# A change to a kernel

A Trainium2 kernel in raw Bass. Each change is traced through the code before it is run; then its result is given, and at the end why.

## The inputs

From the reference program:

~~~python
D_MODEL = 1024
BATCH = 1
SEQ = 1024
DEPTH = 1
N_META = 16
D_CONV = D_MODEL
CONV_WIDTH = 31
HG_HEADS = 8
HG_DK = 128
HG_DV = D_MODEL // HG_HEADS
D_HK = HG_HEADS * HG_DK
D_HV = HG_HEADS * HG_DV
CHUNK = 64
EPS = 1e-6
SPLIT_SIZES = (D_CONV, D_CONV, D_CONV, D_HK, D_HK, D_HV, D_HV, D_MODEL, D_MODEL)
D_IN = D_CONV * 3 + D_HK * 2 + D_HV * 2 + D_MODEL * 2
_first_inputs = first_inputs
_narrow_inputs = first_inputs
LEFT_CHUNKS = 8
BAND = (LEFT_CHUNKS + 1) * CHUNK
ATT_HEAD_DIM = 64
ATT_HEADS = D_MODEL // 128
ATT_WIDTH = ATT_HEADS * ATT_HEAD_DIM
REL_CLIP = 128
CONV_CH = D_MODEL // 4
CONV_K = 3
SG_WIDTH = D_MODEL // 4
SG_GROUPS = 4
SG_GROUP_DIM = SG_WIDTH // SG_GROUPS
SG_BLOCK = 128
GROUP_DIM = 64
MIX_WIDTH = ATT_WIDTH + CONV_CH + SG_WIDTH
N_GROUPS = MIX_WIDTH // GROUP_DIM
IN_WIDTH = 3 * ATT_WIDTH + 3 * CONV_CH + 2 * SG_WIDTH
D_FF = 4 * D_MODEL
_first_inputs_2 = second_inputs
_narrow_inputs_2 = second_inputs
D_MIX = D_MODEL
OFF_Q = 0
def setup_inputs(seed=0):
    out = dict(first_inputs(seed))
    for name, value in second_inputs(seed + 1).items():
        if name != "x":
            out[name + "_2"] = value
    for name, value in third_inputs(seed + 2).items():
        if name != "x":
            out[name + "_3"] = value
    return out
def setup_inputs(seed=0):
    import zlib
    import numpy as np
    out = dict(_drawn_inputs(seed))
    spreads = {}
    factors = {'rel_bias_2': 2.765}
    for name, (base, spread) in spreads.items():
        noise = np.random.default_rng([zlib.crc32(name.encode()), seed]).standard_normal(out[name].shape)
        drawn = base * np.exp(spread * noise) if base else spread * noise
        out[name] = __import__('jax').numpy.asarray(drawn.astype(out[name].dtype))
    for name, factor in factors.items():
        out[name] = (out[name] * factor).astype(out[name].dtype)
    return out
~~~

## The kernel

This version passes the check below. Parts that the changes do not touch are left out, as marked.

~~~python
from contextlib import ExitStack
import numpy as np
import concourse.bass as bass
from concourse import mybir
F = mybir.dt.float32
FR = mybir.dt.float32r
I32 = mybir.dt.int32
ACT = mybir.ActivationFunctionType
ALU = mybir.AluOpType
AX = mybir.AxisListType.X
P = 128
D_MODEL = 1024
T = 1024
KT = 8
META = 16
TM = T + META
TAPS = 31
HIST = TAPS - 1
EPS = 1e-6
LN_EPS = 1e-5
HALVES = (64, 32, 16, 8, 4, 2, 1)
ALPHA = 2.0 ** 0.25
NEG = -1e30
BAND = 640
VECS = {}
# ... lines 26 to 32 left out
NVEC = _n
CONSTS = {}
# ... lines 35 to 40 left out
NCONST = _n
class Lane:
    def __init__(self, eng, sem):
        self.eng, self.sem, self.count, self.seen = eng, sem, 0, {}
    def after(self, *tokens):
        for t in tokens:
            if t is None:
                continue
            if isinstance(t, list):
                self.after(*t)
                continue
            sem, value = t
            if self.seen.get(id(sem), 0) < value:
                self.eng.wait_ge(sem, value)
                self.seen[id(sem)] = value
        return self.eng
    def mark(self, instruction):
        self.count += 1
        instruction.then_inc(self.sem, 1)
        return (self.sem, self.count)
class Port:
    def __init__(self, lane, sem):
        self.lane, self.sem, self.count = lane, sem, 0
    def start(self, out, in_, *tokens):
        if self.count:
            self.lane.after((self.sem, self.count))
        self.lane.after(*tokens)
        self.count += 16
        self.lane.eng.dma_start(out, in_).then_inc(self.sem, 16)
        return (self.sem, self.count)
class Slot:
    def __init__(self, ap):
        self.ap, self.free = ap, []
class Ring:
    def __init__(self, slots):
        self.slots, self.n = slots, 0
    def take(self):
        s = self.slots[self.n % len(self.slots)]
        self.n += 1
        return s
def program(nc, A, stage=99):
    ctx = ExitStack()
    def sem(name):
        return ctx.enter_context(nc.semaphore(name))
    PE = Lane(nc.tensor, sem("pe_done"))
    VE = Lane(nc.vector, sem("dve_done"))
    SE = Lane(nc.scalar, sem("act_done"))
    GP = Lane(nc.gpsimd, sem("pool_done"))
    SP = Lane(nc.sync, sem("sp_done"))
    def sb(name, shape, dt=F, scope=ctx):
        return scope.enter_context(nc.sbuf_tensor(name, shape, dt))
# ... lines 92 to 98 left out
    psum = ctx.enter_context(nc.psum_tensor("psum", [P, 8, 512], F))
    def V(name, i=0, n=1):
        return vec[:, VECS[name][0] + i:VECS[name][0] + i + n]
    def C(name, parts=P):
        a, w = CONSTS[name]
        return cst[0:parts, a:a + w]
    ident, ones = C("ident"), C("ones")
    selA8 = C("selA8").rearrange("p (h m) -> p h m", h=8)
    selB8 = C("selB8", 8).rearrange("p (h m) -> p h m", h=8)
    selA4 = C("selA4").rearrange("p (t m) -> p t m", t=4)
    selB4 = C("selB4", 8).rearrange("p (t m) -> p t m", t=4)
    pairs = Ring([Slot(psum[:, 0:2, :]), Slot(psum[:, 2:4, :])])
    small = Slot(psum[:, 4, :])
    aux = Ring([Slot(psum[:, 5, :]), Slot(psum[:, 6, :]), Slot(psum[:, 7, :])])
    load_port = Ring([Port(SP, sem(f"ld{i}")) for i in range(4)])
    store_port = Ring([Port(SP, sem(f"st{i}")) for i in range(4)])
    w_port = [Port(SP, sem(f"wt{i}")) for i in range(2)]
    stores = []
    def load(out, in_, *tokens):
        return load_port.take().start(out, in_, *tokens)
    def store(out, in_, *tokens):
        t = store_port.take().start(out, in_, *tokens)
        stores.append(t)
        return t
    def act(out, in_, func, *tokens, **kw):
        return SE.mark(SE.after(*tokens).activation(out, in_, func, **kw))
    def tt(out, a, b, op, *tokens, lane=None):
        lane = lane or VE
        return lane.mark(lane.after(*tokens).tensor_tensor(out, a, b, op))
    def ts(out, a, s1, s2, op0, op1, *tokens):
        if s2 is None:
            return VE.mark(VE.after(*tokens).tensor_scalar(out, a, s1, None, op0))
        return VE.mark(VE.after(*tokens).tensor_scalar(out, a, s1, s2, op0, op1))
    def stt(out, a, s, b, op0, op1, *tokens):
        return VE.mark(VE.after(*tokens).scalar_tensor_tensor(out, a, s, b, op0, op1))
    def copy(out, in_, *tokens):
        return VE.mark(VE.after(*tokens).tensor_copy(out, in_))
    def recip(out, in_, *tokens):
        return VE.mark(VE.after(*tokens).reciprocal(out, in_))
    def zero(out, value, *tokens):
        return VE.mark(VE.after(*tokens).memset(out, value))
    def fp(ap):
        return ap.bitcast(F)
    jobs = []
    def pump(n=1):
        for _ in range(n):
            if not jobs:
                return
            try:
                next(jobs[0])
            except StopIteration:
                jobs.pop(0)
    def drain_jobs():
        while jobs:
            pump()
    def finish(job):
        while job in jobs:
            pump()
    NSLAB = A["wts"].shape[0]
    raw_free = [[], []]
# ... lines 159 to 161 left out
    def w_fetch(i):
        if i < NSLAB and i not in raw_got:
            raw_got[i] = w_port[i % 2].start(raw[:, i % 2, :], A["wts"][i], raw_free[i % 2])
    def w_split(i):
        if i < NSLAB and i not in w_got:
            w_fetch(i)
            s = i % 2
            a = act(wh[:, s, :], raw[:, s, :], ACT.Copy, raw_got[i], w_free[s])
            b = tt(wl[:, s, :], raw[:, s, :], fp(wh[:, s, :]), ALU.subtract, a, w_free[s], lane=GP)
            raw_free[s] = [a, b]
            w_got[i] = [a, b]
    slab_no = [0]
    def next_slab():
        i = slab_no[0]
        slab_no[0] += 1
        w_split(i)
        w_fetch(i + 1)
        w_split(i + 1)
        w_fetch(i + 2)
        return i
    h_ready = [[] for _ in range(KT)]
    h_free = [[] for _ in range(KT)]
    def three(i, k):
        s = i % 2
        a, b = wh[:, s, k * 128:(k + 1) * 128], wl[:, s, k * 128:(k + 1) * 128]
        return a, b
    def gemm_fm(meta=False, last=False, src=None, ready=None, nk=KT, koff=0, slab=None, base=0):
        own = slab is None
        i = next_slab() if own else slab
        srch, srcl = src or (hh, hl)
        ready = h_ready if ready is None else ready
        off = META if src is None else 0
        pr = pairs.take()
        PE.after(w_got[i], pr.free)
        if meta:
            PE.after(small.free)
        frees = []
        for k in range(nk):
            PE.after(ready[k])
            a, b = three(i, k + base)
            n = 0
            for w, x in ((a, srch), (b, srch), (a, srcl)):
                first, final = k == 0 and n == 0, k == nk - 1 and n == 2
                for j in range(2):
                    ins = nc.tensor.matmul(pr.ap[:, j, :], w, x[:, k, off + j * 512:off + (j + 1) * 512],
                                           start=first, stop=final)
                if meta:
                    ins = nc.tensor.matmul(small.ap[:, 0:META], w, x[:, k, 0:META], start=first, stop=final)
                n += 1
            if last and k < nk - 1:
                frees.append([PE.mark(ins)])
            if k < nk - 1:
                pump()
        done = PE.mark(ins)
        frees.append([done])
        if own:
            w_free[i % 2] = [done]
        if last:
            for k in range(nk):
                h_free[k] = frees[k]
        pump()
        return pr, done, i
    def gemm_tm(meta=False, last=False):
        i = next_slab()
        pr = pairs.take()
        PE.after(w_got[i], pr.free, *h_ready)
        if meta:
            PE.after(small.free)
        tiles = [(pr.ap[:, t // 4, (t % 4) * 128:(t % 4) * 128 + 128], META + t * 128, 128) for t in range(8)]
        if meta:
            tiles.append((small.ap[0:META, 128:256], 0, META))
        for n, (out, c0, w) in enumerate(tiles):
            for k in range(KT):
                a, b = three(i, k)
                for q, (x, y) in enumerate(((hh, a), (hh, b), (hl, a))):
                    ins = nc.tensor.matmul(out, x[:, k, c0:c0 + w], y, start=(k == 0 and q == 0),
                                           stop=(k == KT - 1 and q == 2))
            if n < 8:
                pump()
        done = PE.mark(ins)
        w_free[i % 2] = [done]
        if last:
            for k in range(KT):
                h_free[k] = [done]
        return pr, done
    def put_h(k, src, *tokens, c0=META, n=T):
        a = act(hh[:, k, c0:c0 + n], src, ACT.Copy, *tokens, h_free[k])
        b = tt(hl[:, k, c0:c0 + n], src, fp(hh[:, k, c0:c0 + n]), ALU.subtract, a, *tokens)
        return [a, b]
    t_vec = load(vec[:, :], A["vec"])
    t_cst = load(cst[:, :], A["cst"])
    for ln in (PE, VE, SE, GP):
        ln.after(t_vec, t_cst)
    def flat(ap):
        return ap.rearrange("p a b -> p (a b)")
    O = B0 = sb("B0", [P, KT, T])
    s0 = ExitStack()
    X0 = sb("X0", [P, KT, TM], F, s0)
    sq0 = sb("sq0", [P, 2, TM], F, s0)
    R0 = sb("R0", [P, TM], F, s0)
    def sums(tiles, sqs, width, lhs=ones, square=True, rows=P, meta=False, tag=None):
        pr = pairs.take()
        PE.after(pr.free)
        if meta:
            PE.after(small.free)
        n = len(tiles)
        for t, (ap, toks) in enumerate(tiles):
            if square:
                q = sqs.take()
                a = act(q.ap[:, 0:width], ap, ACT.Square, toks, q.free)
                src = q.ap
            else:
                a, src = toks, ap
            PE.after(a)
            l = lhs(t) if callable(lhs) else lhs
            off = META if meta else 0
            for j in range(2):
                ins = nc.tensor.matmul(pr.ap[0:rows, j, :], l, src[:, off + j * 512:off + (j + 1) * 512],
                                       start=(t == 0), stop=(t == n - 1))
            if meta:
                ins = nc.tensor.matmul(small.ap[0:rows, 0:META], l, src[:, 0:META],
                                       start=(t == 0), stop=(t == n - 1))
            d = PE.mark(ins)
            if square:
                q.free = [d]
        return pr, d
    tx = [load(X0[:, k, :], A["xin"][k]) for k in range(KT)]
    sqr = Ring([Slot(sq0[:, i, :]) for i in range(2)])
    pr, d = sums([(X0[:, k, :], tx[k]) for k in range(KT)], sqr, TM, meta=True)
    a = act(R0[:, META:TM], flat(pr.ap), ACT.Sqrt, d, scale=1.0 / 1024, bias=EPS)
    b = act(R0[:, 0:META], small.ap[:, 0:META], ACT.Sqrt, d, scale=1.0 / 1024, bias=EPS)
    pr.free, small.free = [a], [b]
    r = recip(R0[:, :], R0[:, :], a, b)
    for k in range(KT):
        c = stt(X0[:, k, :], X0[:, k, :], V("norm_g", k), R0[:, :], ALU.mult, ALU.mult, r, tx[k], d)
# ... lines 297 to 313 left out
    lbv = sb("lbv", [P, 4, 8], F, s1)
    t_mask = load(flat(masks[:, :, :]), A["masks"], s0_done)
    z1 = zero(rmask[:, :], 1.0, s0_done)
    z2 = zero(rmask[:, META:TM].rearrange("p (c t) -> p c t", c=8)[:, :, 0:1], 0.0, z1)
    mx = tt(lbv[:, 0, :], V("lb0", 0, 8), V("lb1", 0, 8), ALU.max, s0_done)
    l0 = tt(lbv[:, 1, :], V("lb0", 0, 8), lbv[:, 0, :], ALU.subtract, mx)
    l1 = tt(lbv[:, 2, :], V("lb1", 0, 8), lbv[:, 0, :], ALU.subtract, mx)
    e0 = act(lbv[:, 1, :], lbv[:, 1, :], ACT.Exp, l0)
    e1 = act(lbv[:, 2, :], lbv[:, 2, :], ACT.Exp, l1)
    l2 = tt(lbv[:, 0, :], lbv[:, 1, :], lbv[:, 2, :], ALU.add, e0, e1)
    l3 = recip(lbv[:, 0, :], lbv[:, 0, :], l2)
    l4 = tt(lbv[:, 1, :], lbv[:, 1, :], lbv[:, 0, :], ALU.mult, l3)
    l5 = ts(lbv[:, 2, :], lbv[:, 1, :], -1.0, 1.0, ALU.mult, ALU.add, l4)
    lb_ready = [l4, l5]
    LB = lbv[:, 1, :]
    OML = lbv[:, 2, :]
    wk = Ring([Slot(work[:, i, :]) for i in range(4)])
    Aslot, kdslot, sslot = Slot(Ab), Slot(kdT), Slot(Sb)
    hd_free = [[], []]
    o_ready = [None] * 8
    A4 = lambda ap: ap.rearrange("p (c t) -> p c t", c=8)
    def half(ap, hs):
        v = ap.rearrange("p (n b) -> p n b", b=2 * hs)
        return v[:, :, 0:hs], v[:, :, hs:2 * hs]
    def hgrn(h, s, tf, tq, tv):
        f, kk, q, v = fb[:, s, :], kb[:, s, :], qb[:, s, :], vb[:, s, :]
        a = ts(f, f, OML[:, h:h + 1], LB[:, h:h + 1], ALU.mult, ALU.add, tf, lb_ready)
        tk = ts(kk, f, -1.0, 1.0, ALU.mult, ALU.add, a, hd_free[s])
        a = ts(f, f, 2.0 ** -63, None, ALU.max, None, a, tk)
        yield
        a = act(f, f, ACT.Ln, a)
        w = wk.take()
        cum = w.ap
        tb = VE.mark(VE.after(a, z2, w.free).tensor_tensor_scan(cum, rmask[:, :], f, 0.0, ALU.mult, ALU.add))
        tb = copy(f, cum, tb)
        w.free = [tb]
        yield
        bx, kx = f[:, META:TM], kk[:, META:TM]
        lastb = A4(bx)[:, :, 127:128]
        te1 = act(ebl[:, s, 0:1], f[:, META - 1:META], ACT.Exp, tb, hd_free[s])
        te2 = act(ebl[:, s, 1:9], lastb.rearrange("p c o -> p (c o)"), ACT.Exp, tb, hd_free[s])
        w = wk.take()
        c1 = tt(A4(w.ap[:, META:TM]), lastb.to_broadcast([P, 8, 128]), A4(bx), ALU.subtract, tb, w.free)
        c2 = tt(w.ap[:, 0:META], f[:, META - 1:META].to_broadcast([P, META]), f[:, 0:META], ALU.subtract,
                tb, w.free)
        e = act(w.ap, w.ap, ACT.Exp, c1, c2)
        kd = tt(w.ap, w.ap, kk, ALU.mult, e, tk)
        yield
        yield
        kfree = []
        for half_ in range(2):
            x = aux.take()
            PE.after(kd, x.free)
            for c in range(4):
                ins = nc.tensor.transpose(x.ap[:, c * 128:(c + 1) * 128],
                                          w.ap[:, META + (4 * half_ + c) * 128:META + (4 * half_ + c + 1) * 128],
                                          ident)
            d = PE.mark(ins)
            g = act(kdT[:, half_ * 512:(half_ + 1) * 512], x.ap, ACT.Copy, d, kdslot.free)
            x.free = [g]
            kfree.append(g)
            yield
        x = aux.take()
        PE.after(x.free)
        d = PE.mark(nc.tensor.transpose(x.ap[0:META, 0:128], w.ap[:, 0:META], ident))
        w.free = [d]
        gm = act(kdm[:, :], x.ap[0:META, 0:128], ACT.Copy, d, kdslot.free)
        x.free = [gm]
        yield
        x = aux.take()
        PE.after(x.free, gm, tv)
        d = PE.mark(nc.tensor.matmul(x.ap[:, 0:128], kdm[:, :], vm[:, s, :], start=True, stop=True))
        ss = copy(Sb[:, 0:128], x.ap[:, 0:128], d, sslot.free)
        x.free = [ss]
        yield
        for g in range(2):
            x = aux.take()
            PE.after(x.free, kfree[g])
            n = 4 if g == 0 else 3
            for c in range(4 * g, 4 * g + n):
                ins = nc.tensor.matmul(x.ap[:, (c % 4) * 128:(c % 4 + 1) * 128], kdT[:, c * 128:(c + 1) * 128],
# ... lines 395 to 402 left out
        kdslot.free = [d]
# ... lines 404 to 470 left out
        w2.free = [d]
        Aslot.free, sslot.free = [d], [d]
# ... lines 473 to 480 left out
        pr.free, small.free = [a], [b]
        tf = [a, b]
        pr, d, _ = gemm_fm()
        tq = act(qb[:, s, :], flat(pr.ap), ACT.Silu, d, hd_free[s])
        pr.free = [tq]
# ... lines 486 to 488 left out
        pr.free, small.free = [a], [b]
# ... lines 490 to 493 left out
    GR = nc.dram_tensor("keep_gr", [KT, P, T], F, kind="Internal").ap()
    GC = nc.dram_tensor("keep_gc", [KT, P, T], F, kind="Internal").ap()
    SZ = nc.dram_tensor("keep_sz", [KT, P, T], F, kind="Internal").ap()
    gr_kept, gc_kept, sz_kept = [None] * 8, [None] * 8, [None] * 8
    def gate_out(buf, dram, m, func):
        pr, d, _ = gemm_fm()
        a = act(buf.ap, flat(pr.ap), func, d, buf.free)
        pr.free = [a]
        t = store(dram[m], buf.ap, a)
        buf.free = [t]
        return t
    gbuf = Ring([Slot(qb[:, 0, :]), Slot(vb[:, 0, :])])
    for g in gbuf.slots:
        g.free = [hd_free[0]]
# ... lines 508 to 521 left out
        q.free = [s1_done]
    pr, d = sums([(O[:, h, :], [o_ready[h]]) for h in range(8)], tr, T, lhs=lambda h: selA8[:, h, :], rows=8)
    a = act(R8[:, :], flat(pr.ap[0:8, :, :]), ACT.Sqrt, d, s1_done, scale=1.0 / 128, bias=EPS)
    pr.free = [a]
# ... lines 526 to 530 left out
        q.free = [za, s1_done]
# ... lines 532 to 537 left out
        pr.free, small.free = [a], [b]
# ... lines 539 to 541 left out
        pr.free, small.free = [a2], [b2]
        t = tt(u.ap[:, HIST - META:], u.ap[:, HIST - META:], w.ap, ALU.mult, a, b, a2, b2)
        w.free = [t]
# ... lines 545 to 547 left out
        u.free = [c]
# ... lines 549 to 552 left out
        pr.free = [a]
# ... lines 554 to 561 left out
        q.free = [t]
        o_ready[m] = t
        sz_kept[m] = gate_out(tr.take(), SZ, m, ACT.Silu)
    def conv_norm():
# ... lines 566 to 593 left out
        R = sg[:, 0, 0:T]
        for j in range(2):
            a = act(R[:, j * 512:(j + 1) * 512], xs[j].ap, ACT.Sqrt, d, sgs[0].free, scale=1.0 / 1024, bias=EPS)
            xs[j].free = [a]
        r = recip(R, R, a)
        yield
        for k in range(8):
            q = tr.take()
            ld = load(q.ap, SZ[k], sz_kept[k], q.free)
            t = tt(Cb[:, k, :], Cb[:, k, :], R, ALU.mult, r, c_ready[k])
            a = act(Cb[:, k, :], Cb[:, k, :], ACT.Silu, t, scale=V("ln_g", k), bias=V("ln_b", k))
            t = tt(Cb[:, k, :], Cb[:, k, :], q.ap, ALU.mult, a, ld)
            q.free = [t]
            c_ready[k] = t
            yield
    jobs.append(conv_norm())
    gb = Ring([Slot(av[:, 0, 0:T]), Slot(av[:, 1, 0:T])])
    gb.slots[0].free, gb.slots[1].free = avs[0].free, avs[1].free
    for m in range(8):
        pr, d, _ = gemm_fm(last=(m == 7))
        buf = gb.take()
        a = act(buf.ap, flat(pr.ap), ACT.Sigmoid, d, buf.free)
        pr.free = [a]
        gc_kept[m] = store(GC[m], buf.ap, a)
        buf.free = [gc_kept[m]]
# ... lines 619 to 621 left out
    M = Cb
    m_ready = [None] * 8
    split_c = [list(t) for t in h_ready]
    gl = Ring([Slot(tmp[:, i, :]) for i in range(3)])
    for a_, b_ in zip(gl.slots, tr.slots):
        a_.free = b_.free
    def fetch(dram, m, kept):
        q = gl.take()
        return q, load(q.ap, dram[m], kept, q.free)
    nxt = fetch(GC, 0, gc_kept[0])
    for m in range(8):
# ... lines 633 to 637 left out
        pr.free, q.free = [t], [t]
# ... lines 639 to 649 left out
        pr.free = [t]
        t = tt(M[:, m, :], M[:, m, :], q.ap, ALU.add, t, m_ready[m])
        q.free = [t]
# ... lines 653 to 655 left out
    class Stats:
        def __init__(self, ring):
            self.banks = [aux.take(), aux.take()]
            self.ring, self.n, self.wait = ring, 0, None
        def add(self, ap, *tokens):
            q = self.ring.take()
            a = act(q.ap, ap, ACT.Square, q.free, *tokens)
            self.flush()
            self.wait = (q, a)
        def flush(self):
# ... lines 666 to 672 left out
            for j in range(2):
                ins = nc.tensor.matmul(self.banks[j].ap, ones, q.ap[:, j * 512:(j + 1) * 512],
                                       start=(self.n == 0), stop=(self.n == 7))
            self.d = PE.mark(ins)
            q.free = [self.d]
            self.n += 1
        def inverse_root(self, R, eps, *tokens):
            self.flush()
            out = []
            for j in range(2):
                r = R[:, j * 512:(j + 1) * 512]
                a = act(r, self.banks[j].ap, ACT.Sqrt, self.d, *tokens, scale=1.0 / 1024, bias=eps)
                self.banks[j].free = [a]
                out.append(recip(r, r, a))
            return out
    X = O
    x_ready = [None] * 8
    st = Stats(Ring([Slot(sg[:, i, 0:T]) for i in range(2)]))
    for q in st.ring.slots:
        q.free = [sgs[0].free, sgs[1].free, c_ready]
    def fetch_x(m):
        q = gl.take()
        return q, load(q.ap, A["xin"][m][:, META:TM], q.free)
    nxt = fetch_x(0)
    for m in range(8):
# ... lines 698 to 702 left out
        pr.free, q.free = [t], [t]
        x_ready[m] = t
        st.add(X[:, m, :], t)
    R = av[:, 0, 0:T]
    r = st.inverse_root(R, EPS, gc_kept)
    st = Stats(st.ring)
    for k in range(8):
        x_ready[k] = stt(X[:, k, :], X[:, k, :], V("final_g", k), R, ALU.mult, ALU.mult, r, x_ready[k])
        st.add(X[:, k, :], x_ready[k])
    if stage == 2:
        for k in range(8):
            store(A["dbg"][k], X[:, k, :], x_ready[k])
        SP.after(*stores)
        return
    XS = nc.dram_tensor("keep_x", [KT, P, T], F, kind="Internal").ap()
    R2 = av[:, 1, 0:T]
    r = st.inverse_root(R2, EPS, gc_kept)
    nr = Ring([Slot(sg[:, 0, 0:T]), Slot(sg[:, 1, 0:T])])
    for q, w in zip(nr.slots, st.ring.slots):
        q.free = w.free
    xs_kept = [None] * 8
    def normed(q, k, name, R, r):
        t = stt(q.ap, X[:, k, :], V(name, k), R, ALU.mult, ALU.mult, r, x_ready[k], q.free)
        h_ready[k] = put_h(k, q.ap, t)
        q.free = list(h_ready[k])
    for k in range(8):
        xs_kept[k] = store(XS[k], X[:, k, :], x_ready[k])
        normed(nr.take(), k, "mix_g", R2, r)
    old = [xs_kept, nr.slots[0].free, nr.slots[1].free, x_ready, r]
    s3.close()
    s2.close()
    aux.slots.append(small)
    s4 = ExitStack()
    qa = sb("qa", [P, 2, T], F, s4)
    ka = sb("ka", [P, 2, T], F, s4)
    va = sb("va", [P, 2, T], F, s4)
    oa = sb("oa", [P, 8, 128], F, s4)
    bias = sb("bias", [P, 2, BAND], F, s4)
    pp = sb("pp", [P, 3, BAND], F, s4)
    pt = sb("pt", [P, 2, BAND], F, s4)
    st2 = sb("st2", [P, 4, 8], F, s4)
    ss2 = sb("ss2", [P, 8], F, s4)
    osq = sb("osq", [P, 8, 64], F, s4)
    zb = sb("zb", [P, T + 2], F, s4)
    gt = sb("gt", [P, 2, T], F, s4)
    vg = sb("vg", [P, 8, 256], F, s4)
    sgw = sb("sgw", [P, 4, 128], F, s4)
    sgc = sb("sgc", [P, 3, 256], F, s4)
    bst = sb("bst", [P, 8, 6], F, s4)
    bag = sb("bag", [P, 8, 2], F, s4)
    R8b = qa[0:8, 0, :]
    MX = B0
    t_sgw = load(flat(sgw[:, :, :]), A["sgw"], old)
    t_sgc = load(flat(sgc[:, :, :]), A["sgc"], old)
    t_ws = tt(sgw[:, :, :], sgw[:, :, :], C("tri").rearrange("p (o t) -> p o t", o=1).to_broadcast([P, 4, 128]),
              ALU.mult, t_sgw)
    zz = zero(zb[:, 0:2], 0.0, old)
    bias_r = Ring([Slot(bias[:, i, :]) for i in range(2)])
    pp_r = Ring([Slot(pp[:, i, :]) for i in range(3)])
    pt_r = Ring([Slot(pt[:, i, :]) for i in range(2)])
    for q in bias_r.slots + pp_r.slots + pt_r.slots:
        q.free = [old]
    S = Slot(psum[:, 4:6, :])
    PT = Slot(psum[:, 6:8, :])
    S.free = [small.free, aux.slots[0].free]
    PT.free = [aux.slots[1].free, aux.slots[2].free]
    qkv_free = [[old], [old]]
    oa_free = [old]
    mx_ready = [None] * 8
    def attention(j, s, tq, tk, tv):
        nonlocal oa_free
        items = [(hh_, i) for hh_ in range(2) for i in range(8)]
        got = {}
        bt = {}
        tb = None
        for n in range(len(items) + 3):
            if n < len(items):
                hh_, i = items[n]
                if i == 0:
                    bq = bias_r.take()
                    bt[hh_] = (bq, load(bq.ap, A["bias"][2 * j + hh_], bq.free))
                bq, tb = bt[hh_]
                nk = min(BAND, 128 * (i + 1))
                k0 = 128 * (i + 1) - nk
                lo = 64 * hh_
                PE.after(S.free, tq, tk)
                sp = flat(S.ap)
                for a0 in range(0, nk, 512):
                    w_ = min(512, nk - a0)
                    ins = nc.tensor.matmul(sp[:, a0:a0 + w_], qa[lo:lo + 64, s, i * 128:(i + 1) * 128],
                                           ka[lo:lo + 64, s, k0 + a0:k0 + a0 + w_], start=True, stop=True)
                d = PE.mark(ins)
                p = pp_r.take()
                c = n % 4
                mx_, nm, rs, ri = (st2[:, c, z:z + 1] for z in range(4))
                t = VE.mark(VE.after(d, tb, p.free).tensor_tensor_reduce(
                    p.ap[:, 0:nk], sp[:, 0:nk], bq.ap[:, BAND - nk:BAND], 1.0, -3.0e38, ALU.add, ALU.max, mx_))
                S.free = [t]
                if i == 7:
                    bq.free = [t]
                t = ts(nm, mx_, -1.0, None, ALU.mult, None, t)
                e = act(p.ap[:, 0:nk], p.ap[:, 0:nk], ACT.Exp, t, bias=nm, accum_out=rs)
                t = recip(ri, rs, e)
                got[n] = [p, nk, k0, ri, e, t, hh_, i]
            m = n - 2
            if 0 <= m < len(items):
                p, nk, k0, ri, e, t, hh_, i = got[m]
                PE.after(PT.free, e)
                px = flat(PT.ap)
                for b_ in range(nk // 128):
                    ins = nc.tensor.transpose(px[:, b_ * 128:(b_ + 1) * 128], p.ap[:, b_ * 128:(b_ + 1) * 128], ident)
                d = PE.mark(ins)
                q = pt_r.take()
                ev = act(q.ap[:, 0:nk], px[:, 0:nk], ACT.Copy, d, q.free)
                p.free = [d]
                PT.free = [ev]
                got[m].append((q, ev))
            m = n - 3
            if 0 <= m < len(items):
                p, nk, k0, ri, e, t, hh_, i, (q, ev) = got.pop(m)
                out = flat(PT.ap)[:, 896:960]
                PE.after(ev, tv, PT.free)
                for b_ in range(nk // 128):
                    kt = k0 // 128 + b_
                    ins = nc.tensor.matmul(out, q.ap[:, b_ * 128:(b_ + 1) * 128],
                                           va[:, s, kt * 128 + 64 * hh_:kt * 128 + 64 * hh_ + 64],
                                           start=(b_ == 0), stop=(b_ == nk // 128 - 1))
                d = PE.mark(ins)
                q.free = [d]
                o = ts(oa[:, i, 64 * hh_:64 * hh_ + 64], out, ri, None, ALU.mult, None, d, t, oa_free)
                PT.free = [o, ev]
                if i == 7:
                    oh = oa[:, :, 64 * hh_:64 * hh_ + 64]
                    t = tt(osq[:, :, :], oh, oh, ALU.mult, o)
                    t = VE.mark(VE.after(t).tensor_reduce(ss2[:, :], osq[:, :, :], AX, ALU.add))
                    a = act(ss2[:, :], ss2[:, :], ACT.Sqrt, t, scale=1.0 / 64, bias=EPS)
                    t = recip(ss2[:, :], ss2[:, :], a)
                    tn = tt(oh, oh, ss2[:, :].rearrange("p (t o) -> p t o", o=1).to_broadcast([P, 8, 64]),
                            ALU.mult, t)
            yield
            if n % 2:
                yield
        qkv_free[s] = [d]
        yield
        PE.after(S.free, tn)
        sp = flat(S.ap)
        for i in range(8):
            ins = nc.tensor.transpose(sp[:, i * 128:(i + 1) * 128], oa[:, i, :], ident)
        d = PE.mark(ins)
        oa_free = [d]
        t = act(MX[:, j, :], sp, ACT.Copy, d, xs_kept[j], scale=V("gg2", j))
        S.free = [t]
        mx_ready[j] = t
    prev = None
    for j in range(4):
        s = j % 2
        pr, d, _ = gemm_fm()
        tq = act(qa[:, s, :], flat(pr.ap), ACT.Copy, d, qkv_free[s], scale=0.125)
        pr.free = [tq]
        pr, d, _ = gemm_fm()
        tk = act(ka[:, s, :], flat(pr.ap), ACT.Copy, d, qkv_free[s])
        pr.free = [tk]
        pr, d = gemm_tm()
        tv = act(va[:, s, :], flat(pr.ap), ACT.Copy, d, qkv_free[s])
        pr.free = [tv]
        if prev is not None:
            finish(prev)
        prev = attention(j, s, tq, tk, tv)
        jobs.append(prev)
    gr_ = Ring([Slot(gt[:, i, :]) for i in range(2)])
    for q in gr_.slots:
        q.free = [old]
    zfree = [zz]
    for m in range(2):
        pr, d, _ = gemm_fm()
        a = act(zb[:, 2:], flat(pr.ap), ACT.Copy, d, zfree)
        pr.free = [a]
        pr, d, _ = gemm_fm()
        z = tt(zb[:, 2:], zb[:, 2:], flat(pr.ap), ALU.mult, d, a)
        pr.free = [z]
        pr, d, _ = gemm_fm()
        q = gr_.take()
        b = act(q.ap, flat(pr.ap), ACT.Copy, d, q.free)
        pr.free = [b]
        y = MX[:, 4 + m, :]
        c = ts(y, zb[:, 0:T], V("cw2", m), None, ALU.mult, None, z, xs_kept[4 + m])
        for w_ in (1, 2):
            c = stt(y, zb[:, w_:w_ + T], V("cw2", 2 * w_ + m), y, ALU.mult, ALU.add, c)
        zfree = [c]
        c = tt(y, y, q.ap, ALU.mult, c, b)
        q.free = [c]
        mx_ready[4 + m] = c
    for m in range(2):
        pr, d, _ = gemm_fm()
        a = act(MX[:, 6 + m, :], flat(pr.ap), ACT.Gelu, d, xs_kept[6 + m])
        pr.free = [a]
        mx_ready[6 + m] = a
    for m in range(2):
        pr, d = gemm_tm(last=(m == 1))
        a = act(vg[:, :, 128 * m:128 * (m + 1)], flat(pr.ap).rearrange("p (t c) -> p t c", t=8), ACT.Gelu, d, old)
        pr.free = [a]
    for i in range(8):
        t = VE.mark(VE.after(a, old).bn_stats(bst[:, i, :], vg[:, i, :]))
    for i in range(8):
        t2 = VE.mark(VE.after(t).bn_aggr(bag[:, i, :], bst[:, i, :]))
    b = act(bag[:, :, 1:2], bag[:, :, 1:2], ACT.Sqrt, t2, scale=1.0, bias=EPS)
    r = recip(bag[:, :, 1:2], bag[:, :, 1:2], b)
    for i in range(8):
        t = ts(vg[:, i, :], vg[:, i, :], bag[:, i, 0:1], bag[:, i, 1:2], ALU.subtract, ALU.mult, r)
    t = tt(vg[:, :, :], vg[:, :, :], sgc[:, 0:1, :].to_broadcast([P, 8, 256]), ALU.mult, t, t_sgc)
    tvg = tt(vg[:, :, :], vg[:, :, :], sgc[:, 1:2, :].to_broadcast([P, 8, 256]), ALU.add, t)
    finish(prev)
    aux2 = Ring([Slot(psum[:, i, :]) for i in range(4, 8)])
    for n, q in enumerate(aux2.slots):
        q.free = [S.free if n < 2 else PT.free]
    for m in range(2):
        for g in range(2):
            x = aux2.take()
            PE.after(x.free, tvg, t_ws)
            for b_ in range(4):
                for w_ in range(2):
                    ins = nc.tensor.matmul(x.ap[64 * w_:64 * w_ + 64, b_ * 128:(b_ + 1) * 128],
                                           vg[:, 4 * g + b_, (2 * m + w_) * 64:(2 * m + w_ + 1) * 64],
                                           sgw[:, 2 * m + w_, :], start=True, stop=True)
            d = PE.mark(ins)
            q = gr_.take()
            u = q.ap[:, 0:512].rearrange("p (b t) -> p b t", b=4)
            t = tt(u, x.ap.rearrange("p (b t) -> p b t", b=4),
                   sgc[:, 2:3, m * 128:(m + 1) * 128].to_broadcast([P, 4, 128]), ALU.add, d, q.free, t_sgc)
            x.free = [t]
            y = MX[:, 6 + m, g * 512:(g + 1) * 512]
            t = tt(y, y, q.ap[:, 0:512], ALU.mult, t, mx_ready[6 + m])
            q.free = [t]
        mx_ready[6 + m] = t
    pr, d = sums([(MX[:, 4 + k, :], [mx_ready[4 + k]]) for k in range(4)], gr_, T,
                 lhs=lambda k: selA4[:, k, :], rows=8)
    a = act(R8b[:, :], flat(pr.ap[0:8, :, :]), ACT.Sqrt, d, qkv_free, scale=1.0 / 64, bias=EPS)
    pr.free = [a]
    r = recip(R8b[:, :], R8b[:, :], a)
    for k in range(4):
        for g in range(2):
            x = aux2.take()
            d = PE.mark(PE.after(x.free, r).matmul(x.ap, selB4[:, k, :], R8b[:, g * 512:(g + 1) * 512],
                                                   start=True, stop=True))
            y = MX[:, 4 + k, g * 512:(g + 1) * 512]
            t = stt(y, y, V("gg2", 4 + k), x.ap, ALU.mult, ALU.mult, d, mx_ready[4 + k])
            x.free = [t]
        mx_ready[4 + k] = t
    for k in range(8):
        h_ready[k] = put_h(k, MX[:, k, :], mx_ready[k])
    split_m = [list(t) for t in h_ready]
    mix_done = [tvg, d, t, mx_ready, split_m, qkv_free, oa_free]
    s4.close()
    aux = aux2
    s5 = ExitStack()
    hdh = sb("hdh", [P, 4, T], FR, s5)
# ... lines 959 to 961 left out
    mean5 = sb("mean5", [P, T], F, s5)[:, :]
    sqr = Ring([Slot(t5[:, i, :]) for i in range(3)])
    tr = Ring([Slot(t5[:, 3 + i, :]) for i in range(3)])
    for q in sqr.slots + tr.slots:
        q.free = [mix_done]
    hd_free4 = [[mix_done] for _ in range(4)]
    hd_ready = [None] * 4
    def fetch_xs(m):
        q = tr.take()
        return q, load(q.ap, XS[m], q.free)
    st = Stats(sqr)
    nxt = fetch_xs(0)
    for m in range(8):
# ... lines 975 to 979 left out
        pr.free, q.free = [t], [t]
        x_ready[m] = t
        st.add(X[:, m, :], t)
    r = st.inverse_root(R5, EPS, mix_done)
    for k in range(8):
        normed(tr.take(), k, "mlp_g2", R5, r)
    def mlp(after_last):
        for g in range(8):
            for k in range(4):
                pr, d, _ = gemm_fm(last=(g == 7 and k == 3))
                q = tr.take()
                a = act(q.ap, flat(pr.ap), ACT.Relu, d, q.free)
                pr.free = [a]
                t = tt(q.ap, q.ap, q.ap, ALU.mult, a)
                a = act(hdh[:, k, :], q.ap, ACT.Copy, t, hd_free4[k])
                b = tt(hdl[:, k, :], q.ap, fp(hdh[:, k, :]), ALU.subtract, a)
                q.free = [b]
                hd_ready[k] = [a, b]
            for m2 in range(4):
                i = next_slab()
                for w_ in range(2):
                    m = 2 * m2 + w_
                    pr, d, _ = gemm_fm(src=(hdh, hdl), ready=hd_ready, nk=4, slab=i, base=4 * w_)
                    x_ready[m] = tt(X[:, m, :], X[:, m, :], flat(pr.ap), ALU.add, d, x_ready[m], *h_ready)
                    pr.free = [x_ready[m]]
# ... lines 1005 to 1009 left out
    st = Stats(sqr)
    mlp(lambda m: st.add(X[:, m, :], x_ready[m]))
    r = st.inverse_root(R5, EPS, *h_ready)
    for k in range(8):
        x_ready[k] = stt(X[:, k, :], X[:, k, :], V("fin_g2", k), R5, ALU.mult, ALU.mult, r, x_ready[k])
# ... lines 1015 to 1022 left out
    split3 = [list(t) for t in h_ready]
    b2_done = [x_ready, split3, hd_free4, r, [q.free for q in tr.slots + sqr.slots]]
    s5.close()
    s6 = ExitStack()
# ... lines 1027 to 1045 left out
    Y = B0
    t_wp = load(flat(wp[:, :, :]), A["w_pool"], b2_done)
    z1 = zero(pre[:, :, 0:3], 0.0, b2_done)
    z2 = zero(v3[:, :, :, 128:129], 1.0, b2_done)
    z3 = zero(shf, 0.0, b2_done)
    z4 = zero(C3[:, 0, :], 0.0, b2_done)
    i_, f_, a_, u_, w_ = row[:, 0, :], row[:, 1, :], pb[0:4, 0, :], pb[0:4, 1, :], h3[0:4, :]
    pr, d, _ = gemm_fm()
    g1 = act(i_, flat(pr.ap[0:4, :, :]), ACT.Copy, d, b2_done)
    g2 = act(f_, flat(pr.ap[32:36, :, :]), ACT.Copy, d, b2_done)
    pr.free = [g1, g2]
    t = ts(i_, i_, V("b_i")[0:4, :], None, ALU.add, None, g1)
    ti = t
    t = ts(f_, f_, V("b_f")[0:4, :], None, ALU.add, None, g2)
    a = act(a_, f_, ACT.Abs, t)
    a = act(a_, a_, ACT.Exp, a, scale=-1.0)
    a = act(a_, a_, ACT.Ln, a, bias=1.0)
    t = ts(f_, f_, 0.0, None, ALU.min, None, t, a)
    t = tt(f_, f_, a_, ALU.subtract, t)
    t1 = zero(w_, 1.0, b2_done)
    t1 = zero(w_.rearrange("p (c t) -> p c t", c=8)[:, :, 0:1], 0.0, t1)
    ta = VE.mark(VE.after(t, t1).tensor_tensor_scan(a_, w_, f_, 0.0, ALU.mult, ALU.add))
# ... lines 1068 to 1086 left out
        ins = nc.tensor.transpose(x.ap[:, 64 + 4 * c:68 + 4 * c], w_[:, c * 128:(c + 1) * 128], ident[0:4, 0:4])
# ... lines 1088 to 1090 left out
    x.free = [t_eT]
# ... lines 1092 to 1095 left out
    y_ready = [None] * 8
    def conv4(src, dst, m, free, dfree, scale=None):
        c = ts(dst, src[:, 0:T], V("cw3", m), None, ALU.mult, None, *free, *dfree)
        for w in range(1, 4):
            c = stt(dst, src[:, w:w + T], V("cw3", 8 * w + m), dst, ALU.mult, ALU.add, c)
        a = act(dst, dst, ACT.Silu, c)
        return c, a
    def mlstm(h, s, tq, tk, tv, to):
        nonlocal Pm_free, kd_free, C_free, h3_free
        q, k, v, o = q3[:, s, :], k3[:, s, :], v3[:, s, :, :], o3[:, s, :]
# ... lines 1106 to 1215 left out
        tq = out[0]
        tk = ts(k3[:, s, :], k3[:, s, :], 128.0 ** -0.5, None, ALU.mult, None, out[1])
        pr, d = gemm_tm()
        tv = act(v3[:, s, :, 0:128], flat(pr.ap).rearrange("p (t c) -> p t c", t=8), ACT.Copy, d, hd3_free[s], z2)
        pr.free = [tv]
        pr, d, _ = gemm_fm()
        to = act(o3[:, s, :], flat(pr.ap), ACT.Sigmoid, d, hd3_free[s])
        pr.free = [to]
# ... lines 1224 to 1229 left out
        q.free = [t_uT, t_eT]
# ... lines 1231 to 1234 left out
        pr.free = [t0]
# ... lines 1236 to 1249 left out
        q.free = [t4, t5_]
# ... lines 1251 to 1276 left out
        q.free = [mix_done]
    hd_free4 = [[mix_done] for _ in range(4)]
    class Sums:
        def __init__(self):
            self.banks = [aux.take(), aux.take()]
            self.n = 0
        def add(self, ap, *tokens):
            if self.n == 0:
                PE.after(self.banks[0].free, self.banks[1].free)
            PE.after(*tokens)
            for j in range(2):
                ins = nc.tensor.matmul(self.banks[j].ap, ones, ap[:, j * 512:(j + 1) * 512],
                                       start=(self.n == 0), stop=(self.n == 7))
            self.n += 1
            self.d = PE.mark(ins)
# ... lines 1292 to 1315 left out
        pr.free, q.free = [x_ready[m]], [x_ready[m]]
# ... lines 1317 to 1320 left out
    def split_x(k):
        h_ready[k] = put_h(k, X[:, k, :], x_ready[k])
        x_ready[k] = ts(X[:, k, :], X[:, k, :], ALPHA, None, ALU.mult, None, h_ready[k])
# ... lines 1324 to 1326 left out
    def summed(m):
        pend.append(m)
        if len(pend) > 1:
            k = pend.pop(0)
            sm2.add(X[:, k, :], x_ready[k])
# ... lines 1332 to 1336 left out
    def cut(w, cols):
        return [w[:, c:c + 128].reshape(8, 128, 128).transpose(1, 0, 2).reshape(128, 1024) for c in cols]
    def mlp(up, down):
        out = []
        for g in range(8):
            out += cut(up, [512 * g + 128 * k for k in range(4)])
            d = down[512 * g:512 * (g + 1)].reshape(4, 128, 4, 2, 128).transpose(2, 1, 3, 0, 4)
            out += [d[m].reshape(128, 1024) for m in range(4)]
        return out
# ... lines 1346 to 1376 left out
    def put(name, a):
        c0, w = CONSTS[name]
        cst[:a.shape[0], c0:c0 + w] = a.reshape(a.shape[0], -1)
# ... lines 1380 to 1406 left out
    def put(name, a):
        c0, w = VECS[name]
        v[:, c0:c0 + w] = a.reshape(w, 128).T
# ... lines 1410 to 1437 left out
    bias = I["rel_bias_2"][0][:, rel]
# ... lines 1439 to 1455 left out
_INS = ("xin", "wts", "vec", "cst", "masks", "bias", "sgw", "sgc", "w_pool")
def kernel(**inputs):
# ... lines 1458 to 1461 left out
    arrays, A = {}, {}
    for name in _INS:
        a = np.ascontiguousarray(laid[name])
        arrays["in_" + name] = a
        A[name] = nc.dram_tensor("in_" + name, a.shape, F, kind="ExternalInput").ap()
    A["out"] = nc.dram_tensor("out_y", [KT, P, T], F, kind="ExternalOutput").ap()
# ... lines 1468 to 1472 left out
~~~

## The check

Each version is built for the chip and then run in the instruction-level simulator with its race detector on. The run must end, and the outputs must be finite and agree with the reference within bounds. A version can fail by a data race, a semaphore race, a deadlock, NaN or inf, wrong values, a read of memory that it has not written, or a refusal by the build. The simulator fills memory that was never written with NaN and refuses most reads of bytes that still belong to an earlier tile. The race detector takes semaphore waits and drains, with what follows from them, as order. Queue order serves between TensorE's matmuls and transposes, except in the row-tile case below; on another engine it does not order a compute instruction's write after an earlier compute instruction's read, whatever the distance. It also counts as data races, when nothing orders them, two engines on one PSUM bank and 32-partition quadrant, reads included; two matmuls from different row tiles of one tiling mode into one bank and quadrant; and two Pool instructions in which different Q7 cores both read or both write the same 16 partitions, the cores being counted from each operand's start partition. A wait on an engine's compute instruction covers its earlier compute instructions. Most reads of SBUF or PSUM bytes last written under another tensor's name are refused, padding included.

## Change 1, to the kernel above

~~~diff
--- before.py
+++ after.py
@@ -236,10 +236,12 @@
                 for q, (x, y) in enumerate(((hh, a), (hh, b), (hl, a))):
                     ins = nc.tensor.matmul(out, x[:, k, c0:c0 + w], y, start=(k == 0 and q == 0),
                                            stop=(k == KT - 1 and q == 2))
-            if n < 8:
+            if n < len(tiles) - 1:
                 pump()
         done = PE.mark(ins)
         w_free[i % 2] = [done]
+        if not meta:
+            pump()
         if last:
             for k in range(KT):
                 h_free[k] = [done]
@@ -742,6 +744,7 @@
     pt = sb("pt", [P, 2, BAND], F, s4)
     st2 = sb("st2", [P, 4, 8], F, s4)
     ss2 = sb("ss2", [P, 8], F, s4)
+    rsum = sb("rsum", [P, 2, 8], F, s4)
     osq = sb("osq", [P, 8, 64], F, s4)
     zb = sb("zb", [P, T + 2], F, s4)
     gt = sb("gt", [P, 2, T], F, s4)
@@ -763,9 +766,9 @@
     for q in bias_r.slots + pp_r.slots + pt_r.slots:
         q.free = [old]
     S = Slot(psum[:, 4:6, :])
-    PT = Slot(psum[:, 6:8, :])
-    S.free = [small.free, aux.slots[0].free]
-    PT.free = [aux.slots[1].free, aux.slots[2].free]
+    TL, PT, OUT = Slot(psum[:, 5, 0:128]), Slot(psum[:, 6, :]), Slot(psum[:, 7, :])
+    S.free = TL.free = [small.free, aux.slots[0].free]
+    PT.free, OUT.free = aux.slots[1].free, aux.slots[2].free
     qkv_free = [[old], [old]]
     oa_free = [old]
     mx_ready = [None] * 8
@@ -774,84 +777,97 @@
         items = [(hh_, i) for hh_ in range(2) for i in range(8)]
         got = {}
         bt = {}
-        tb = None
+        tn = qkv_free[s]
         for n in range(len(items) + 3):
-            if n < len(items):
-                hh_, i = items[n]
-                if i == 0:
-                    bq = bias_r.take()
-                    bt[hh_] = (bq, load(bq.ap, A["bias"][2 * j + hh_], bq.free))
-                bq, tb = bt[hh_]
-                nk = min(BAND, 128 * (i + 1))
-                k0 = 128 * (i + 1) - nk
-                lo = 64 * hh_
-                PE.after(S.free, tq, tk)
-                sp = flat(S.ap)
-                for a0 in range(0, nk, 512):
-                    w_ = min(512, nk - a0)
-                    ins = nc.tensor.matmul(sp[:, a0:a0 + w_], qa[lo:lo + 64, s, i * 128:(i + 1) * 128],
-                                           ka[lo:lo + 64, s, k0 + a0:k0 + a0 + w_], start=True, stop=True)
-                d = PE.mark(ins)
-                p = pp_r.take()
-                c = n % 4
-                mx_, nm, rs, ri = (st2[:, c, z:z + 1] for z in range(4))
-                t = VE.mark(VE.after(d, tb, p.free).tensor_tensor_reduce(
-                    p.ap[:, 0:nk], sp[:, 0:nk], bq.ap[:, BAND - nk:BAND], 1.0, -3.0e38, ALU.add, ALU.max, mx_))
-                S.free = [t]
-                if i == 7:
-                    bq.free = [t]
-                t = ts(nm, mx_, -1.0, None, ALU.mult, None, t)
-                e = act(p.ap[:, 0:nk], p.ap[:, 0:nk], ACT.Exp, t, bias=nm, accum_out=rs)
-                t = recip(ri, rs, e)
-                got[n] = [p, nk, k0, ri, e, t, hh_, i]
-            m = n - 2
-            if 0 <= m < len(items):
-                p, nk, k0, ri, e, t, hh_, i = got[m]
-                PE.after(PT.free, e)
-                px = flat(PT.ap)
-                for b_ in range(nk // 128):
-                    ins = nc.tensor.transpose(px[:, b_ * 128:(b_ + 1) * 128], p.ap[:, b_ * 128:(b_ + 1) * 128], ident)
-                d = PE.mark(ins)
-                q = pt_r.take()
-                ev = act(q.ap[:, 0:nk], px[:, 0:nk], ACT.Copy, d, q.free)
-                p.free = [d]
-                PT.free = [ev]
-                got[m].append((q, ev))
             m = n - 3
-            if 0 <= m < len(items):
-                p, nk, k0, ri, e, t, hh_, i, (q, ev) = got.pop(m)
-                out = flat(PT.ap)[:, 896:960]
-                PE.after(ev, tv, PT.free)
+            if m >= 0:
+                p, nk, k0, e, hh_, i, q, ev = got.pop(m)
+                out = OUT.ap[:, 64 * i:64 * i + 64]
+                PE.after(ev, tv, OUT.free)
                 for b_ in range(nk // 128):
                     kt = k0 // 128 + b_
                     ins = nc.tensor.matmul(out, q.ap[:, b_ * 128:(b_ + 1) * 128],
                                            va[:, s, kt * 128 + 64 * hh_:kt * 128 + 64 * hh_ + 64],
                                            start=(b_ == 0), stop=(b_ == nk // 128 - 1))
+                dv = PE.mark(ins)
+                q.free = [dv]
+            if n < len(items):
+                hh2, i2 = items[n]
+                if i2 == 0:
+                    bq = bias_r.take()
+                    bt[hh2] = (bq, load(bq.ap, A["bias"][2 * j + hh2], bq.free))
+                bq, tb = bt[hh2]
+                nk2 = min(BAND, 128 * (i2 + 1))
+                k2 = 128 * (i2 + 1) - nk2
+                lo = 64 * hh2
+                PE.after(S.free, tq, tk)
+                sp = flat(S.ap)
+                if nk2 > 512:
+                    PE.after(TL.free)
+                for a0 in range(0, nk2, 512):
+                    w_ = min(512, nk2 - a0)
+                    ins = nc.tensor.matmul(sp[:, a0:a0 + w_], qa[lo:lo + 64, s, i2 * 128:(i2 + 1) * 128],
+                                           ka[lo:lo + 64, s, k2 + a0:k2 + a0 + w_], start=True, stop=True)
+                ds = PE.mark(ins)
+            if n < len(items):
+                p2 = pp_r.take()
+                c = n % 4
+                mx_, nm2 = (st2[:, c, z:z + 1] for z in range(2))
+                rs = rsum[:, hh2, i2:i2 + 1]
+                t = VE.mark(VE.after(ds, tb, p2.free).tensor_tensor_reduce(
+                    p2.ap[:, 0:nk2], sp[:, 0:nk2], bq.ap[:, BAND - nk2:BAND], 1.0, -3.0e38, ALU.add, ALU.max, mx_))
+                S.free = [t]
+                if nk2 > 512:
+                    TL.free = [t]
+                if i2 == 7:
+                    bq.free = [t]
+                t = ts(nm2, mx_, -1.0, None, ALU.mult, None, t)
+                got[n] = [p2, nk2, k2, None, hh2, i2]
+            yield
+            if 0 <= n - 2 < len(items):
+                g = got[n - 2]
+                p3, nk3 = g[0], g[1]
+                q3_ = pt_r.take()
+                ev3 = []
+                PE.after(g[3], PT.free)
+                if nk3 > 512:
+                    d = PE.mark(PE.after(TL.free).transpose(TL.ap, p3.ap[:, 512:640], ident))
+                    TL.free = [act(q3_.ap[:, 512:640], TL.ap, ACT.Copy, d, q3_.free)]
+                    ev3 += TL.free
+                w3 = min(512, nk3)
+                for b_ in range(w3 // 128):
+                    ins = nc.tensor.transpose(PT.ap[:, b_ * 128:(b_ + 1) * 128], p3.ap[:, b_ * 128:(b_ + 1) * 128],
+                                              ident)
                 d = PE.mark(ins)
-                q.free = [d]
-                o = ts(oa[:, i, 64 * hh_:64 * hh_ + 64], out, ri, None, ALU.mult, None, d, t, oa_free)
-                PT.free = [o, ev]
-                if i == 7:
-                    oh = oa[:, :, 64 * hh_:64 * hh_ + 64]
-                    t = tt(osq[:, :, :], oh, oh, ALU.mult, o)
-                    t = VE.mark(VE.after(t).tensor_reduce(ss2[:, :], osq[:, :, :], AX, ALU.add))
-                    a = act(ss2[:, :], ss2[:, :], ACT.Sqrt, t, scale=1.0 / 64, bias=EPS)
-                    t = recip(ss2[:, :], ss2[:, :], a)
-                    tn = tt(oh, oh, ss2[:, :].rearrange("p (t o) -> p t o", o=1).to_broadcast([P, 8, 64]),
-                            ALU.mult, t)
-            yield
-            if n % 2:
+                PT.free = [act(q3_.ap[:, 0:w3], PT.ap[:, 0:w3], ACT.Copy, d, q3_.free)]
+                p3.free = [d]
+                g += [q3_, ev3 + PT.free]
+            if n < len(items):
+                got[n][3] = act(p2.ap[:, 0:nk2], p2.ap[:, 0:nk2], ACT.Exp, t, tn, bias=nm2, accum_out=rs)
+            if m >= 0 and i == 7:
+                oh = oa[:, :, 64 * hh_:64 * hh_ + 64]
+                r = recip(rsum[:, hh_, :], rsum[:, hh_, :], e)
+                wide = lambda ap: ap.rearrange("p (t o) -> p t o", o=1).to_broadcast([P, 8, 64])
+                o = tt(oh, OUT.ap.rearrange("p (t c) -> p t c", t=8), wide(rsum[:, hh_, :]), ALU.mult, dv, r, oa_free)
+                OUT.free = [o]
+                t = tt(osq[:, :, :], oh, oh, ALU.mult, o)
+                t = VE.mark(VE.after(t).tensor_reduce(ss2[:, :], osq[:, :, :], AX, ALU.add))
+                a = act(ss2[:, :], ss2[:, :], ACT.Sqrt, t, scale=1.0 / 64, bias=EPS)
+                t = recip(ss2[:, :], ss2[:, :], a)
+                tn = tt(oh, oh, wide(ss2[:, :]), ALU.mult, t)
+            if n in (5, 9, 13):
                 yield
+        d = dv
         qkv_free[s] = [d]
         yield
-        PE.after(S.free, tn)
+        PE.after(S.free, TL.free, tn)
         sp = flat(S.ap)
         for i in range(8):
             ins = nc.tensor.transpose(sp[:, i * 128:(i + 1) * 128], oa[:, i, :], ident)
         d = PE.mark(ins)
         oa_free = [d]
         t = act(MX[:, j, :], sp, ACT.Copy, d, xs_kept[j], scale=V("gg2", j))
-        S.free = [t]
+        S.free = TL.free = [t]
         mx_ready[j] = t
     prev = None
     for j in range(4):
@@ -914,7 +930,7 @@
     finish(prev)
     aux2 = Ring([Slot(psum[:, i, :]) for i in range(4, 8)])
     for n, q in enumerate(aux2.slots):
-        q.free = [S.free if n < 2 else PT.free]
+        q.free = [S.free, TL.free, PT.free, OUT.free]
     for m in range(2):
         for g in range(2):
             x = aux2.take()
~~~

### Trace

1. The hunks in order.
 - `gemm_tm`: one pump moves behind `PE.mark(ins)` when `meta` is false.
 - `rsum`, [P, 2, 8] fp32, 64 bytes per partition, is added to `s4`.
 - PSUM slots: `PT` was banks 6 and 7. Now `TL` is bank 5 columns 0 to 127, `PT` is bank 6 and `OUT` is bank 7. `S` keeps banks 4 and 5.
 - `attention`: the weighted-sum matmuls come first, then scores, a yield, transposes, exp and a per-half epilogue. The row sums go to `rsum`, and the division is done once per half.
 - The tail waits on `TL.free` too, and `aux2` slots take all four frees.

2. `gemm_tm`. Without `meta` there are 8 tiles, so pumps follow tiles 0 to 6, then `done`, then one more: eight, as before. With `meta` there are 9 tiles, so pumps follow tiles 0 to 7. Could a pumped job take a PE count between the last matmul and its mark? Before, without `meta`, it could; now `mark` comes first. `w_free` is set before the late pump, and attention touches neither it nor `h_free`.

3. Python state. `got[n]` starts as `[p2, nk2, k2, None, hh2, i2]`. Entry 3 is filled at trip n by the exp, and `g += [q3_, ev3 + PT.free]` at trip n+2 makes eight entries. The pop at trip n+3 unpacks eight names. `ev3 += TL.free` extends only `ev3`. Between the reduction and the exp, no line rebinds `t`, `tn`, `nm2` or `rs`. At trip 18 m is 15; transposes run through trip 17. Each yield falls where no PE instruction awaits a mark.

4. Bank 5. Item i has width min(640, 128(i+1)), so only i ≥ 4 writes `sp[:, 512:640]`, which are exactly `TL`'s columns.
 - Trip 4: scores wait `S.free` and `TL.free`, and the reduction sets both to its token.
 - Trip 6: scores 6, then reduction 6 sets `TL.free`. The transpose of item 4 waits on it, and the ACT copy becomes `TL.free`.
 - Trip 7: scores 7 wait for that copy, so VectorE and ScalarE never read bank 5 together.
 - Trip 8: item 8 is 128 wide and uses bank 4 only, while the transpose of item 6 waits for the copy of trip 7, which followed reduction 7.
 - Trips 16 and 17 transpose items 14 and 15; the tail waits for the last copy and `S.free`.
Can row tiles clash between the halves (`lo` 0 and 64)? Every reuse of these score columns passes through a reduction wait, so no two such matmuls are unordered.

5. Banks 6 and 7. Each transpose group waits for the previous `PT` copy. `OUT` receives item i at columns 64i to 64i+63, with `start` on each group's first matmul. The PSUM page of the Trainium skill says that this clears bits over the bank, not data. Groups run one after another on PE, so an earlier finished group keeps its sums. At trip 10 the eighth group ends with `dv`, and `o` waits for `dv` and reads all 512 columns. `OUT.free = [o]`, and trip 11's matmul waits for it. No VectorE access falls between.

6. `pp` and `pt`. Item n+3 takes item n's `pp` slot. Its free token is `d` of trip n+2, issued after both the `TL` and the `PT` transposes, so the wait covers both. For `pt`, item k's copies at trip k+2 reuse the slot of item k−2, whose `dv` was set at trip k+1. The weighted sum waits for both copies through `ev`.

7. `st2`. Columns repeat every four items. Reduction n+4 overwrites `mx_`, last read by VectorE's negation n, and queue order is not enough there. Reduction n+4 waits for the transposes of item n+1, which waited for exp n+1, which waited for negation n+1. That wait covers negation n and exp n, so `mx_` and `nm2` are both safe. Sixteen items per job keep the cycle across jobs.

8. `rsum`. Who writes it before the reciprocal? The exps of items 0 to 7 fill all eight columns of half 0, and `e` is item 7's exp, which covers the earlier ones. The bytes are fresh in `s4`; the first exp waits `tn = qkv_free[s]`, which is `[old]`, before overwriting the previous owner.
 Question: in job 1, `qkv_free[1]` is still `[old]`, so can its exp overwrite sums that job 0's `o` is reading? In job 0 the ACT square root waits for the VectorE reduce into `ss2`, which follows `o`. That instruction precedes job 1's exps on ACT, and `finish(prev)` ends job 0 before job 1 is appended. The read is therefore ordered.
 For the reciprocal over older VectorE reads, `e` carries the same chain.

9. Epilogue. `oh` is [P, 8, 64], `OUT.ap` split with t=8 is [P, 8, 64], and `wide` broadcasts [P, 8, 1]. One input is PSUM and one SBUF, which VectorE allows. Scaling row block i by its own reciprocal gives the former value. `osq` and `ss2` are overwritten in half 1 after waits on `o` and `t`, both later than half 0's last read. `oa` is protected across jobs by `oa_free`, the tail's transposes, which waited for `tn`.

10. Deadlock. Each token refers to an instruction already issued. At trip 10 exp 10 is issued ahead of the epilogue; exp 11 then waits for `tn`, whose own ACT square root was issued before it. PE at trip 11 waits for `o`, which needs only instructions already issued. The queues form no cycle.

11. Hand-over. `qkv_free[s] = [d]` with `d = dv` of trip 18, later than every score, so q, k and v reuse is covered, as is `R8b`. `S.free = TL.free = [t]` guards the next job's bank 5. `aux2` slots wait for all of `S`, `TL`, `PT` and `OUT`. The initial frees match: `aux.slots[0..2]` are banks 5, 6 and 7, and `small` is bank 4. The 64-byte growth is small, and the full total includes left-out allocations, so it cannot be formed.

12. Weighing. No fault was found. The riskiest new access is the `TL` transpose into bank 5 beside the score tail, closed by `if nk2 > 512: PE.after(TL.free)` together with `TL.free = [t]`. Next is `rsum` across jobs, closed by the ACT square root's wait. The forecast is that the version passes.

Verdict before the run: it passes the check (chance of passing: 88 in 100).

### Result

The version passed the check.

## Why change 1 passed

A near version failed with a data race:

~~~text
PsumBankConflict: PSUM bank conflict (core 0): DVE READ(psum) and the earlier PE WRITE(psum) both use PSUM bank 7, partitions 0-31, and nothing orders them: the earlier instruction is PE instruction #7807 and engine DVE is only synchronized with PE instructions through #7800.
Prior Instruction I-12390 :  PE Matmult out=[dt.float32@psum_set+3584:[[4096, 128], [1, 128]]] in=[dt.float32@cst_set:[[2160, 128], [1, 128]], dt.float32@pp_set+1152:[[1920, 128], [1, 128]]] start_tensor_calc=True stop_tensor_calc=True is_transpose=True tile_size=(128, 128) tile_position=(0, 0)  update:S[pe_done]++1
[cut]
~~~

From that version to this one (the hunks that bear on the fault; 5 others are left out):

~~~diff
--- before.py
+++ after.py
@@ -764,7 +767,7 @@
         q.free = [old]
     S = Slot(psum[:, 4:6, :])
-    PT = Slot(psum[:, 6:8, :])
-    S.free = [small.free, aux.slots[0].free]
-    PT.free = [aux.slots[1].free, aux.slots[2].free]
+    TL, PT, OUT = Slot(psum[:, 5, 0:128]), Slot(psum[:, 6, :]), Slot(psum[:, 7, :])
+    S.free = TL.free = [small.free, aux.slots[0].free]
+    PT.free, OUT.free = aux.slots[1].free, aux.slots[2].free
     qkv_free = [[old], [old]]
     oa_free = [old]
@@ -775,11 +778,11 @@
         got = {}
         bt = {}
-        ofree = PT.free
+        tn = qkv_free[s]
         for n in range(len(items) + 3):
             m = n - 3
             if m >= 0:
-                p, nk, k0, nm, e, r, hh_, i, q, ev = got.pop(m)
-                out = flat(PT.ap)[:, 896:960]
-                PE.after(ev, tv, ofree)
+                p, nk, k0, e, hh_, i, q, ev = got.pop(m)
+                out = OUT.ap[:, 64 * i:64 * i + 64]
+                PE.after(ev, tv, OUT.free)
                 for b_ in range(nk // 128):
                     kt = k0 // 128 + b_
@@ -805,55 +810,56 @@
                                            ka[lo:lo + 64, s, k2 + a0:k2 + a0 + w_], start=True, stop=True)
                 ds = PE.mark(ins)
-            if m >= 0:
-                o = ts(oa[:, i, 64 * hh_:64 * hh_ + 64], out, r[0], None, ALU.mult, None, dv, r[1], oa_free)
-                ofree = [o]
-            if 0 <= n - 1 < len(items):
-                g = got[n - 1]
-                c = (n - 1) % 4
-                g[5] = (st2[:, c, 3:4], recip(st2[:, c, 3:4], st2[:, c, 2:3], g[4]))
             if n < len(items):
                 p2 = pp_r.take()
                 c = n % 4
-                mx_, nm2, rs = (st2[:, c, z:z + 1] for z in range(3))
+                mx_, nm2 = (st2[:, c, z:z + 1] for z in range(2))
+                rs = rsum[:, hh2, i2:i2 + 1]
                 t = VE.mark(VE.after(ds, tb, p2.free).tensor_tensor_reduce(
                     p2.ap[:, 0:nk2], sp[:, 0:nk2], bq.ap[:, BAND - nk2:BAND], 1.0, -3.0e38, ALU.add, ALU.max, mx_))
                 S.free = [t]
+                if nk2 > 512:
+                    TL.free = [t]
                 if i2 == 7:
                     bq.free = [t]
                 t = ts(nm2, mx_, -1.0, None, ALU.mult, None, t)
-                got[n] = [p2, nk2, k2, nm2, None, None, hh2, i2]
-            if n % 2:
-                yield
+                got[n] = [p2, nk2, k2, None, hh2, i2]
+            yield
             if 0 <= n - 2 < len(items):
                 g = got[n - 2]
                 p3, nk3 = g[0], g[1]
-                PE.after(PT.free, g[4])
-                px = flat(PT.ap)
-                for b_ in range(nk3 // 128):
-                    ins = nc.tensor.transpose(px[:, b_ * 128:(b_ + 1) * 128], p3.ap[:, b_ * 128:(b_ + 1) * 128],
+                q3_ = pt_r.take()
+                ev3 = []
+                PE.after(g[3], PT.free)
+                if nk3 > 512:
+                    d = PE.mark(PE.after(TL.free).transpose(TL.ap, p3.ap[:, 512:640], ident))
+                    TL.free = [act(q3_.ap[:, 512:640], TL.ap, ACT.Copy, d, q3_.free)]
+                    ev3 += TL.free
+                w3 = min(512, nk3)
+                for b_ in range(w3 // 128):
+                    ins = nc.tensor.transpose(PT.ap[:, b_ * 128:(b_ + 1) * 128], p3.ap[:, b_ * 128:(b_ + 1) * 128],
                                               ident)
                 d = PE.mark(ins)
-                q3_ = pt_r.take()
-                ev3 = act(q3_.ap[:, 0:nk3], px[:, 0:nk3], ACT.Copy, d, q3_.free)
+                PT.free = [act(q3_.ap[:, 0:w3], PT.ap[:, 0:w3], ACT.Copy, d, q3_.free)]
                 p3.free = [d]
-                PT.free = [ev3]
-                g += [q3_, ev3]
+                g += [q3_, ev3 + PT.free]
             if n < len(items):
-                got[n][4] = act(p2.ap[:, 0:nk2], p2.ap[:, 0:nk2], ACT.Exp, t, bias=nm2, accum_out=rs)
+                got[n][3] = act(p2.ap[:, 0:nk2], p2.ap[:, 0:nk2], ACT.Exp, t, tn, bias=nm2, accum_out=rs)
             if m >= 0 and i == 7:
                 oh = oa[:, :, 64 * hh_:64 * hh_ + 64]
+                r = recip(rsum[:, hh_, :], rsum[:, hh_, :], e)
+                wide = lambda ap: ap.rearrange("p (t o) -> p t o", o=1).to_broadcast([P, 8, 64])
+                o = tt(oh, OUT.ap.rearrange("p (t c) -> p t c", t=8), wide(rsum[:, hh_, :]), ALU.mult, dv, r, oa_free)
+                OUT.free = [o]
                 t = tt(osq[:, :, :], oh, oh, ALU.mult, o)
                 t = VE.mark(VE.after(t).tensor_reduce(ss2[:, :], osq[:, :, :], AX, ALU.add))
                 a = act(ss2[:, :], ss2[:, :], ACT.Sqrt, t, scale=1.0 / 64, bias=EPS)
                 t = recip(ss2[:, :], ss2[:, :], a)
-                tn = tt(oh, oh, ss2[:, :].rearrange("p (t o) -> p t o", o=1).to_broadcast([P, 8, 64]),
-                        ALU.mult, t)
-            if n < len(items) + 2:
+                tn = tt(oh, oh, wide(ss2[:, :]), ALU.mult, t)
+            if n in (5, 9, 13):
                 yield
         d = dv
-        PT.free = [PT.free, o]
         qkv_free[s] = [d]
         yield
-        PE.after(S.free, tn)
+        PE.after(S.free, TL.free, tn)
         sp = flat(S.ap)
         for i in range(8):
~~~

The place most easily broken is bank 7, where VectorE reads the weighted sums while TensorE keeps transposing. The near version had `PT` over banks 6 and 7. Its transposes waited `PE.after(PT.free, g[4])`, with `PT.free = [ev3]`. Inside the loop the read `o = ts(oa[...], out, ...)` was recorded only in `ofree`, which the next weighted sum waited for; `PT.free = [PT.free, o]` came only after the loop.

So a fifth transpose block could write bank 7 during `o`. The message fits: `psum_set+3584` is bank 7, column 0, and `pp_set+1152` is block 4 of `pp` slot 1 (640 + 512). A `dv` at #7800, two score matmuls and five transposes end at #7807. That is likely trip 6 of the first job, transposing item 4; the message does not name the reading line.

In this version bank 7 holds only `OUT`, `PT` is bank 6, and the fifth block goes to `TL` in bank 5. VectorE reads bank 7 once per half, after `dv`; `OUT.free = [o]` and `PE.after(ev, tv, OUT.free)` hold the next write. In the passing kernel before the change, `PT.free = [o, ev]` covered the shared bank.

The deciding rule, in the message and the PSUM page alike: two engines on one bank and quadrant must be ordered, whatever the columns.

On a chip. No chip run of this version is shown, and a pass in the simulator leaves that open.

The trace in hindsight. The forecast was right. Step 5 decided it, by tracing the single read of bank 7 and `OUT.free`; step 4 did the same for bank 5. Step 3 is false in one clause: "Between the reduction and the exp, no line rebinds `t`". `t = ts(nm2, mx_, -1.0, ...)` rebinds it, and the exp then waits for the negation, which is the token it needs. The other counts hold: eight entries, transposes through trip 17, 64 bytes for `rsum`, eighth group at trip 10. The pass settles, in the simulator, the doubts on `rsum` across jobs and the `st2` columns, and, at the build, the unformed space total. Apart from that space total, no step rested on left-out lines or a guess.

To carry over. When a change delays or moves a PSUM read, list every TensorE write to that bank, transposes at other columns included, and check that each waits for the read's token. Where regions get separate free lists, check that no two of them share a bank without a common wait.
